# A change to a kernel

A Trainium2 kernel in raw Bass. Each change is traced through the code before it is run; then its result is given, and at the end why.

## The inputs

From the reference program:

~~~python
D_MODEL = 1024
BATCH = 1
SEQ = 512
DEPTH = 2
N_MIXERS = 2
N_LAYERS_A = (DEPTH + 1) // 2
N_LAYERS_B = DEPTH // 2
FOX_HEADS = 16
FOX_HEAD_DIM = D_MODEL // FOX_HEADS
Q_BLOCK = 128
FOX_IN = 4 * D_MODEL + FOX_HEADS
RET_HEADS = 4
RET_QK_DIM = D_MODEL // RET_HEADS
RET_V_DIM = 2 * D_MODEL // RET_HEADS
RET_CHUNK = 128
RET_IN = 2 * RET_HEADS * RET_QK_DIM + 2 * RET_HEADS * RET_V_DIM
N_GROUPS = 4
EXPERTS_PER_GROUP = 8
N_EXPERTS = N_GROUPS * EXPERTS_PER_GROUP
TOP_K = 2
EXPERT_FF = D_MODEL // 2
MOE_BLOCK = 128
EPS = 1e-6
NEG_INF = -1e30
ROPE_BASE = 10000.0
F32 = jnp.float32
GRID_W = 64
CTX_LEN = 256
ROPE_THETA = 10000.0
NORM_EPS = 1e-6
HEAD_DIM = 64
A_HEADS = 8
A_KV_HEADS = 2
A_WINDOW = 128
A_BLOCK = 128
B_HEADS = 8
B_Q_LORA = 384
B_KV_LORA = 256
B_NOPE = 64
B_ROPE = 32
B_V = 64
B_BLOCK = 128
C_HEADS = 16
C_KH = 8
C_KW = 16
A_WIDTH = A_HEADS * HEAD_DIM
A_KV_WIDTH = A_KV_HEADS * HEAD_DIM
B_WIDTH = B_HEADS * B_V
AB_MIX = A_WIDTH + B_WIDTH
def setup_inputs(seed=0):
    out = dict(first_inputs(seed))
    for name, value in second_inputs(seed + 1).items():
        if name != "x":
            out[name + "_2"] = value
    return out
def setup_inputs(seed=0):
    import zlib
    import numpy as np
    out = dict(_drawn_inputs(seed))
    spreads = {}
    factors = {'ret_gn_gain': 5.112,
     'norm_mix': 3.351,
     'router_group_b': 4.847,
     'router_expert_b': 5.041,
     'norm_final': 2.852,
     'ctx_2': 2.843,
     'ada_b_2': 7.329,
     'norm_g_2': 8.0,
     'a_sink_2': 8.0,
     'b_q_norm_g_2': 8.0,
     'b_w_uq_2': 4.763,
     'b_kv_norm_g_2': 8.0,
     'c_rpb_2': 7.887}
    for name, (base, spread) in spreads.items():
        noise = np.random.default_rng([zlib.crc32(name.encode()), seed]).standard_normal(out[name].shape)
        drawn = base * np.exp(spread * noise) if base else spread * noise
        out[name] = __import__('jax').numpy.asarray(drawn.astype(out[name].dtype))
    for name, factor in factors.items():
        out[name] = (out[name] * factor).astype(out[name].dtype)
    return out
~~~

## The kernel

This version passes the check below. Parts that the changes do not touch are left out, as marked.

~~~python
from contextlib import ExitStack
import numpy as np
import concourse.bass as bass
from concourse import mybir
F32 = mybir.dt.float32
U32 = mybir.dt.uint32
ALU = mybir.AluOpType
ACT = mybir.ActivationFunctionType
AXX = mybir.AxisListType.X
P = 128
D = 1024
KC = D // P
SEQ, CTX = 512, 256
NT, NCT = SEQ // P, CTX // P
# ... lines 15 to 93 left out
def build(nc, io):
    ctx = ExitStack()
    with ctx:
# ... lines 97 to 99 left out
        def sem(name):
            if name not in sems:
                sems[name] = ctx.enter_context(nc.semaphore(name))
            return sems[name]
        def dram(name, shape):
            return nc.dram_tensor(name, shape, F32, kind="Internal").ap()
        H = sb("H", [P, NT, D])
# ... lines 107 to 119 left out
        s2 = rt[:, 10, 0:64].rearrange("p (a b) -> p a b", a=4)
# ... lines 121 to 129 left out
        arena = sb("arena", [P, arena_f])
# ... lines 131 to 147 left out
        class Count:
            def __init__(self, name):
                self.sem, self.n = sem(name), 0
            def on(self, ins):
                self.n += 1
                ins.then_inc(self.sem, 1)
                return self.n
            def then(self, eng, ins):
                self.on(ins)
                eng.wait_ge(self.sem, self.n)
        dve_step = Count("dve_step")
        act_step = Count("act_step")
        w_ready = [sem(f"w_ready{i}") for i in range(RING)]
# ... lines 161 to 183 left out
        timeline = []
        done = {e: sem(f"done_{e}") for e in ("pe", "act", "dve", "pool")}
        class Stage:
            kind = None
            def __init__(self, tag):
# ... lines 189 to 191 left out
                timeline.append(self)
            def inline(self):
                timeline.remove(self)
                return self
            def s(self, name):
                return sem(f"{self.kind or self.tag}_{name}")
# ... lines 198 to 204 left out
            def pool(self, pool): pass
            def sp(self, sp): pass
        class Start(Stage):
# ... lines 208 to 222 left out
            def sp(self, sp):
                for t in range(NT):
                    sp.dma_start(H[:, t, :], io["x"][0, t * P:(t + 1) * P, :]).then_inc(self.s(f"rows{t}"), 16)
                    if t == 0:
                        sp.dma_start(cst[:, :], io["consts"]).then_inc(self.s("const"), 16)
        def clear_blocks(sp):
            sp.dma_start(HC[:, :, :], io["ctx_2"][0].rearrange("(t p) d -> p t d", p=P)).then_inc(sem("start_context"), 16)
            sp.wait_ge(sem("start_zero"), 1)
            for x, b0, b1 in ((xg_dram, SPARE // BR + NE, SPARE // BR + NE + EXTRA), (y_dram, 0, 2 * SEQ // BR + EXTRA)):
                x = x[b0 * BR:b1 * BR, :]
                n = x.shape[0] // P * P
                sp.dma_start(x[0:n].rearrange("(n p) d -> p n d", p=P),
                             Start.ZERO.unsqueeze(1).broadcast_to([P, n // P, D])).then_inc(sem("start_cleared"), 16)
                if n < x.shape[0]:
                    sp.dma_start(x[n:], Start.ZERO[0:x.shape[0] - n, :]).then_inc(sem("start_cleared"), 16)
        def blocks_cleared(eng):
            eng.wait_ge(sem("start_context"), 16)
            eng.wait_ge(sem("start_cleared"), 16 * 4)
# ... lines 241 to 314 left out
        class RawNorm(Stage):
# ... lines 316 to 324 left out
            def row(self, t):
                return H[:, t, :]
# ... lines 327 to 381 left out
            def act(self, act):
                even = range(0, NT, 2)
                for t in even:
                    i = act.activation(self.junks[0], H[:, t, :], ACT.Square, accum_out=st[:, 0, t:t + 1])
# ... lines 386 to 391 left out
            def dve(self, dve):
                for t in range(1, NT, 2):
                    dve_step.then(dve, dve.tensor_tensor_reduce(self.junks[1], H[:, t, :], H[:, t, :], 1.0, 0.0,
# ... lines 395 to 401 left out
        class FirstNorm(RawNorm):
            def act(self, act):
                for t in range(0, NT, 2):
                    act.wait_ge(sem(f"start_rows{t}"), 16)
                super().act(act)
            def dve(self, dve):
                for t in range(1, NT, 2):
                    dve.wait_ge(sem(f"start_rows{t}"), 16)
                dve.wait_ge(sem("start_const"), 16)
                super().dve(dve)
            def rows_there(self, pe, g):
                if g == 0:
                    pe.wait_ge(sem("start_const"), 16)
                for t in (2 * g, 2 * g + 1):
                    pe.wait_ge(sem(f"start_rows{t}"), 16)
        class Products(Stage):
# ... lines 418 to 423 left out
            def behind(self, norm):
                self.gate = norm.quarters()
                self.slack |= {(e, other): 1 for e in ("pe", "pool") for other in ("pe", "dve", "act")}
# ... lines 427 to 492 left out
            def pool(self, pool):
                self.drains(pool, "p")
# ... lines 495 to 665 left out
        class OutProj(Stage):
# ... lines 667 to 684 left out
            def row(self, t):
                return H[:, t, :] if t < NT else HC[:, t - NT, :]
# ... lines 687 to 729 left out
            def pool(self, pool):
                if self.layer is None:
                    return
                for n, (t, half) in enumerate(self.jobs()):
                    dst = self.row(t)[:, half * BANK:(half + 1) * BANK]
                    pool.wait_ge(self.s("added"), self.at("added") + n + 1)
                    pool.tensor_tensor(dst, self.tmp[:, n % 2, :], dst, ALU.add).then_inc(self.s("summed"), 1)
# ... lines 737 to 899 left out
        def seven_proj(tag, halves, w, layer):
# ... lines 901 to 920 left out
            for b in range(2):
# ... lines 922 to 932 left out
                def add(s, m, made, b=b):
                    dst = H[:, 2 * s:2 * s + 2, BANK * b + 256 * m:BANK * b + 256 * (m + 1)]
# ... lines 935 to 939 left out
        class LastProj(OutProj):
            Y, G, JUNK = region(4096, NT, D), region(8192, D), region(9216, D)
            def act(self, act):
                act.dma_start(self.G, io["final_g_2"].partition_broadcast(P)).then_inc(sem("last_gain"), 16)
                super().act(act)
                for t in range(NT):
                    act.wait_ge(self.s("summed"), self.at("summed") + 2 * t + 2)
                    if t:
                        act.wait_ge(sem("last_squared"), t)
                    act.activation(self.JUNK, H[:, t, :], ACT.Square, accum_out=st[:, 0, t:t + 1]).then_inc(sem("last_squared"), 1)
            def sp(self, sp):
                Weights.load(sp, self.unit)
                for t in range(NT):
                    sp.wait_ge(sem("last_made"), t + 1)
                    sp.dma_start(io["out"][0, t * P:(t + 1) * P, :], self.Y[:, t, :]).then_inc(sem("last_stored"), 16)
                sp.wait_ge(sem("last_stored"), 16 * NT)
            def made(self, dve, t):
                ms, tmp, y, r = (st[:, j, t:t + 1] for j in range(4))
                dve.wait_ge(sem("last_squared"), t + 1)
                dve_step.then(dve, dve.tensor_scalar(ms, ms, 1.0 / D, EPS, ALU.mult, ALU.add))
                root_of(dve, ms, y, tmp, r)
                dve.scalar_tensor_tensor(self.Y[:, t, :], H[:, t, :], r, self.G, ALU.mult, ALU.mult).then_inc(sem("last_made"), 1)
            def between(self, dve, n):
                if n == 0:
                    dve.wait_ge(sem("last_gain"), 16)
# ... lines 965 to 972 left out
        def route_weights(pool, layer):
            for dst, src in ((wr[:, :, 0:N_GROUPS], io["router_group_w"][layer].rearrange("(c p) g -> p c g", p=P)),
# ... lines 975 to 977 left out
                pool.dma_start(dst, src).then_inc(sem("route_loaded"), 16)
        class RouteProj(OutProj):
# ... lines 980 to 986 left out
            def r(self, name):
                return sem(f"route_{name}")
# ... lines 989 to 992 left out
            def pool(self, pool):
                pool.wait_ge(*self.n("loaded", 64))
                if self.l == 0:
                    blocks_cleared(pool)
                pool.wait_ge(*self.n("kept", 16 * 2))
                pool.wait_ge(*self.n("listed", 1))
                pool.memset(XT[:, :, :].rearrange("p c n -> p (c n)")[:, 0:2 * D], 0.0).then_inc(self.r("lists"), 1)
                pool.wait_ge(*self.n("lists", 2))
                self.experts.rows(pool, 1)
            def turn(self, pe, t):
# ... lines 1003 to 1005 left out
                for half in range(2):
                    for c in range(4):
                        i = pe.transpose(bank(self.free(half))[:, c * P:(c + 1) * P], H[:, t, (4 * half + c) * P:(4 * half + c + 1) * P], ident)
# ... lines 1009 to 1063 left out
            def first_rows(self, pe, t, c0, c1):
                pe.wait_ge(*self.n("first", t // 2 + 1))
                for c in range(c0, c1):
                    i = pe.matmul(psum[:, self.bank0 * BANK + c * P:self.bank0 * BANK + (c + 1) * P], H[:, t, c * P:(c + 1) * P],
# ... lines 1068 to 1078 left out
            def act(self, act):
                def square(t):
                    act.wait_ge(self.s("added"), self.at("added") + 2 * t + 2)
                    i = act.activation(self.rows[:, t, :], H[:, t, :], ACT.Square, accum_out=st[:, 0, t:t + 1])
# ... lines 1083 to 1089 left out
                def scale(g):
                    act.wait_ge(*self.n("rstd", g + 1))
                    act.wait_ge(*self.n("squared", 2 * g + 2))
                    for t in range(2 * g, 2 * g + 2):
                        act.activation(self.rows[:, t, :], H[:, t, :], ACT.Copy, scale=st[:, 3, t:t + 1]).then_inc(self.r("rowed"), 1)
# ... lines 1095 to 1203 left out
            def dve(self, dve):
                def step(i):
                    dve_step.then(dve, i)
                def add(n):
                    t, half = self.jobs()[n]
                    dst = H[:, t, half * BANK:(half + 1) * BANK]
# ... lines 1210 to 1308 left out
        class ContextWeights:
            units, value, per, freed = [], [], [0, 0], {}
            loaded = [sem("context_w0"), sem("context_w1")]
# ... lines 1312 to 1348 left out
        class ContextLane(Stage):
# ... lines 1350 to 1369 left out
            def norm_act(self, act, rows, junk):
                act_step.then(act, act.activation(junk, HC[:, 0, :], ACT.Square, accum_out=s2[:, 0, 0:1]))
                act.activation(junk, HC[:, 1, :], ACT.Square, accum_out=s2[:, 0, 1:2]).then_inc(self.norm.s("squares"), 1)
                act.wait_ge(*self.norm.till("rstd", 1))
                act.activation(rows[:, 0, :], HC[:, 0, :], ACT.Copy, scale=s2[:, 3, 0:1]).then_inc(self.norm.s("rows_a"), 1)
# ... lines 1375 to 1382 left out
            def norm_dve(self, dve, rows):
                ms, y, t, r = (s2[:, j, 0:2] for j in (0, 1, 2, 3))
# ... lines 1385 to 1388 left out
                dve.tensor_scalar(rows[:, 1, :], HC[:, 1, :], s2[:, 3, 1:2], None, ALU.mult).then_inc(self.norm.s("rows_v"), 1)
# ... lines 1390 to 1408 left out
        class ContextMixing(ContextLane):
# ... lines 1410 to 1492 left out
            def lora_act(self, act):
                self.latent.all_taken(act)
                for t in range(NCT):
                    act_step.then(act, act.activation(self.LJUNK, self.CQ[t], ACT.Square, accum_out=s2[:, 0, 4 + t:5 + t]))
                    i = act.activation(self.LJUNK[:, 0:KV_LORA], self.CKV[:, t, :], ACT.Square, accum_out=s2[:, 0, 6 + t:7 + t])
# ... lines 1498 to 1501 left out
                for t in range(NCT):
                    act.activation(self.CKV[:, t, :], self.CKV[:, t, :], ACT.Copy, scale=s2[:, 3, 6 + t:7 + t]).then_inc(self.lora.s("rows_a"), 1)
# ... lines 1504 to 1513 left out
            def lora_dve(self, dve):
                dve.wait_ge(*self.lora.till("squares", 1))
                for j, width in ((4, Q_LORA), (6, KV_LORA)):
                    ms = s2[:, 0, j:j + 2]
                    dve_step.then(dve, dve.tensor_scalar(ms, ms, 1.0 / width, EPS, ALU.mult, ALU.add))
                root_of(dve, *(s2[:, j, 4:8] for j in (0, 1, 2, 3)))
                dve.nop().then_inc(self.lora.s("rstd"), 1)
                for t in range(NCT):
                    dve.tensor_scalar(self.CQ[t], self.CQ[t], s2[:, 3, 4 + t:5 + t], None, ALU.mult).then_inc(self.lora.s("rows_v"), 1)
# ... lines 1523 to 1709 left out
            def stored(self, act):
                act.wait_ge(self.s("kept"), 16 * 7)
        class ContextValues(ContextLane):
# ... lines 1713 to 1762 left out
            def act(self, act, e, part):
# ... lines 1764 to 1774 left out
                if e == 16:
                    act.wait_ge(*self.norm.till("rows_a", 1))
                    act.dma_start(HC[:, 0, :], io["norm_final"].partition_broadcast(P)).then_inc(sem("second_gain"), 16)
# ... lines 1778 to 1799 left out
            def stored(self, act):
                act.wait_ge(self.s("kept"), 32)
        class Experts(Stage):
# ... lines 1803 to 1808 left out
            def __init__(self, tag, layer, after, route, lane):
                super().__init__(tag)
                self.lane = lane
# ... lines 1812 to 1834 left out
            def s(self, name):
                return sem(f"{self.tag if name[:2] == 'x_' else self.kind}_{name}")
# ... lines 1837 to 1855 left out
            def sp(self, sp):
# ... lines 1857 to 1872 left out
                for e in (NE - LATE - 2, NE - LATE - 1):
                    sp.wait_ge(*self.stored(e))
# ... lines 1875 to 1893 left out
            def result(self, pool, e):
                pool.wait_ge(self.s("y"), self.at("y") + e + 1)
                at = bass.IndirectOffsetOnAxis(ap=lists[:, e:e + 1], axis=0)
                pool.indirect_dma_start(self.y_halves, at, self.Y[e % 2], None, bounds_check=4 * SEQ - 1, oob_is_err=False)\
                    .then_inc(self.s(f"stored{e % 2}"), 16)
            def stored(self, e):
                name = f"stored{e % 2}"
                return self.s(name), self.at(name) + 16 * (e // 2 + 1)
# ... lines 1902 to 1930 left out
            def pe(self, pe):
# ... lines 1932 to 1943 left out
                for e in range(NE):
# ... lines 1945 to 1957 left out
                    self.lane.pe(pe, e, 0)
                    pe.wait_ge(self.s("h"), self.at("h") + e + 1)
                    self.turn_h(pe).then_inc(self.s("h_turned"), 1)
                    self.lane.pe(pe, e, 1)
# ... lines 1962 to 2007 left out
            def collect_early(self, dve):
                for t in range(NT):
                    dve.wait_ge(self.s(f"got{t}"), self.at(f"got{t}") + 16)
                    for k in range(2):
                        i = dve.scalar_tensor_tensor(H[:, t, :], self.YG[:, t, k, :], self.route.EARLY_GATES[:, k, t:t + 1], H[:, t, :],
# ... lines 2013 to 2015 left out
            def late_sum(self, dve, t):
                dve.wait_ge(self.s("late_weighed"), self.at("late_weighed") + t + 1)
                dve.tensor_tensor(H[:, t, :], psum[:, self.SUMS[t] * BANK:(self.SUMS[t] + 2) * BANK], H[:, t, :], ALU.add)\
# ... lines 2019 to 2034 left out
            def dve(self, dve):
                for e in range(NE):
# ... lines 2037 to 2042 left out
                    self.lane.dve(dve, e, 0)
# ... lines 2044 to 2047 left out
                    self.lane.dve(dve, e, 1)
# ... lines 2049 to 2065 left out
            def act(self, act):
                def result(e):
                    act.wait_ge(self.s("downed"), self.at("downed") + e + 1)
                    if e >= 2:
                        act.wait_ge(*self.stored(e - 2))
                    act.activation(self.Y[e % 2], bank(5), ACT.Copy).then_inc(self.s("y"), 1)
                for e in range(NE):
# ... lines 2073 to 2076 left out
                    self.lane.act(act, e, 0)
                    self.lane.act(act, e, 1)
# ... lines 2079 to 2082 left out
                for half in range(2):
                    act.wait_ge(*self.stored(NE - LATE - 2 + half))
                    act.activation(self.Y[half], bank(self.LATE_BANKS[half]), ACT.Copy).then_inc(self.s("y"), 1)
                self.lane.finished(act)
# ... lines 2087 to 2100 left out
            def pool(self, pool):
                self.lane.first_weights(pool)
                for e in range(NE):
                    if e % 2 and e // 2 + 2 < NE // 2:
                        pool.wait_ge(self.s("turned"), self.at("turned") + e // 2 + 1)
                        self.rows(pool, e // 2 + 2)
                    if 0 < e <= NE - LATE:
                        self.result(pool, e - 1)
                    self.lane.next_weights(pool, e)
                self.lane.weights_used(pool)
                n = pool.value_load(ovn[0:1, 0:1], min_val=0, max_val=EXTRA)
                with pool.If(n > 0):
                    pool.dma_start(self.route.rows, x_dram.rearrange("(p t) d -> p t d", t=NT)).then_inc(self.s("x_scattered"), 16)
                    pool.wait_ge(self.s("x_scattered"), 16)
                    for t in range(NT):
                        for k in range(2):
                            pool.indirect_dma_start(xg_dram, bass.IndirectOffsetOnAxis(ap=top8i[:, 1, t, k:k + 1], axis=0),
                                                    self.route.rows[:, t, :], None).then_inc(self.s("x_scattered"), 16)
                    pool.wait_ge(self.s("x_scattered"), 16 * (2 * NT + 1))
                    pool.wait_ge(self.s("x_done"), 1)
                    pool.wait_ge(*self.summed(NT))
                    for n, (t, k) in enumerate((t, k) for t in range(NT) for k in range(2)):
                        late = bass.IndirectOffsetOnAxis(ap=didx[:, k, t:t + 1], axis=0)
                        row = self.route.rows[:, n % 4, :]
                        pool.indirect_dma_start(row, None, y_dram, late, bounds_check=2 * SEQ + EXTRA * BR - 1, oob_is_err=False)\
                            .then_inc(self.s("x_scattered"), 16)
                        pool.wait_ge(self.s("x_scattered"), 16 * (2 * NT + 1 + n + 1))
                        pool.tensor_scalar(row, row, self.route.OVER_GATES[:, k, t:t + 1], None, ALU.mult).then_inc(self.s("x_done"), 1)
                        pool.wait_ge(self.s("x_done"), 2 * n + 2)
                        pool.tensor_tensor(H[:, t, :], row, H[:, t, :], ALU.add).then_inc(self.s("x_done"), 1)
                        pool.wait_ge(self.s("x_done"), 2 * n + 3)
        class CombineNorm(RawNorm):
            JUNK = region(3 * NT * D, D)
            def __init__(self, tag, experts):
                super().__init__(tag, gain_cols(V_MIX + KC), diag=2 * NT * D)
                self.experts, self.lane = experts, experts.lane
                self.slack = {(e, other): 1 for e in ("pe", "dve", "act") for other in ("pe", "dve", "act")}
            def totals(self):
                return dict(super().totals(), squares=NT)
            def rows_there(self, pe, g):
                pe.wait_ge(*self.experts.summed(2 * g + 2))
            def act(self, act):
                for t in range(NT):
                    act.wait_ge(*self.experts.summed(t + 1))
                    if t:
                        act.wait_ge(self.s("squares"), self.at("squares") + t)
                    act.activation(self.JUNK, H[:, t, :], ACT.Square, accum_out=st[:, 0, t:t + 1]).then_inc(self.s("squares"), 1)
                self.take_turned(act)
                self.lane.stored(act)
            def dve(self, dve):
                ms, t_, y, r = (st[:, j, 0:NT] for j in range(4))
                dve.wait_ge(self.s("squares"), self.at("squares") + NT)
                dve_step.then(dve, dve.tensor_scalar(ms, ms, 1.0 / D, EPS, ALU.mult, ALU.add))
                root_of(dve, ms, y, t_, r)
                self.diagonals(dve, r)
                self.scale_columns(dve)
        class CombineNorms(RawNorm):
            Z = region(2 * NT * D, NT, D)
            G, JUNK = HC[:, 0, :], region(13312, D)
            one, two = slice(0, NT), slice(NT, 2 * NT)
            def __init__(self, tag, experts):
                super().__init__(tag, lambda c: amod[:, 0, c, 0:1], lambda c: modc[:, 0, c, 0:1], diag=NT * D)
                self.experts, self.lane = experts, experts.lane
                self.slack = {(e, other): 1 for e in ("pe", "dve", "act") for other in ("pe", "dve", "act")}
            def totals(self):
                return dict(super().totals(), squares=2 * NT, rows_v=NT)
            def row(self, t):
                return self.Z[:, t, :]
            def rows_there(self, pe, g):
                pe.wait_ge(self.s("rows_v"), self.at("rows_v") + 2 * g + 2)
            def act(self, act):
                for k in range(2):
                    for t in range(NT):
                        n = NT * k + t
                        act.wait_ge(*((self.s("rows_v"), self.at("rows_v") + t + 1) if k else self.experts.summed(t + 1)))
                        if n:
                            act.wait_ge(self.s("squares"), self.at("squares") + n)
                        act.activation(self.JUNK, (self.Z if k else H)[:, t, :], ACT.Square, accum_out=s2[:, 0, n:n + 1])\
                            .then_inc(self.s("squares"), 1)
                self.take_turned(act)
                self.add_shift(act)
                self.lane.stored(act)
            def dve(self, dve):
                dve.wait_ge(sem("second_gain"), 16)
                for t in range(NT):
                    dve.wait_ge(*self.experts.summed(t + 1))
                    dve.tensor_tensor(self.Z[:, t, :], H[:, t, :], self.G, ALU.mult).then_inc(self.s("rows_v"), 1)
                dve.wait_ge(self.s("squares"), self.at("squares") + 2 * NT)
                ms, both = s2[:, 0, self.one], s2[:, 0, self.two]
                dve_step.then(dve, dve.tensor_scalar(ms, ms, 1.0 / D, EPS, ALU.mult, ALU.add))
                dve_step.then(dve, dve.tensor_scalar(s2[:, 1, self.two], ms, EPS, None, ALU.mult))
                dve_step.then(dve, dve.scalar_tensor_tensor(both, both, 1.0 / D, s2[:, 1, self.two], ALU.mult, ALU.add))
                root_of(dve, both, s2[:, 2, self.two], s2[:, 1, self.two], s2[:, 3, self.one])
                self.diagonals(dve, s2[:, 3, self.one])
# ... lines 2195 to 2205 stand in the diff
                self.half, self.z, self.c, self.nc_, self.tmp, self.QT, self.KT = half, z, c, nc_, tmp, QT, KT
                self.us, self.lead = (), 0
            def ds(self, name):
                return sem(f"decay_{name}")
            def sp(self, sp):
                for u in self.us:
                    Weights.load(sp, u)
                if not self.half:
                    clear_blocks(sp)
            def pool(self, pool):
                self.pool_sums(pool)
                pool.memset(self.QT[64:66, :, :], 1.0).then_inc(self.ds("ones"), 1)
                pool.memset(self.KT[64:66, :, :], 1.0).then_inc(self.ds("ones"), 1)
                pool.wait_ge(self.ds("ones"), 2 * self.half + 2)
                if not self.half:
                    pool.wait_ge(self.ds("cum"), 1)
                for h in range(8):
                    g = 8 * self.half + h
                    pool.dma_start(self.QT[64:65, h, :], self.c[g:g + 1, :]).then_inc(self.ds("laid"), 16)
                    pool.dma_start(self.KT[65:66, h, :], self.nc_[g:g + 1, :]).then_inc(self.ds("laid"), 16)
                if self.half:
                    route_weights(pool, 0)
                pool.wait_ge(self.ds("laid"), 16 * 16 * (self.half + 1))
            def dve(self, dve):
                if not self.half:
                    self.drains(dve, "v", 0, self.lead)
                    z, c, tmp = self.z[0:FOX_H], self.c[0:FOX_H], self.tmp[0:FOX_H]
                    self.taken(dve, self.jobs[self.lead - 1])
                    dve.scalar_tensor_tensor(tmp, z, -1.0, z, ALU.mult, ALU.max).then_inc(self.ds("abs"), 1)
                    dve.wait_ge(self.ds("log"), 2)
                    dve_step.then(dve, dve.scalar_tensor_tensor(tmp, z, 0.0, tmp, ALU.min, ALU.subtract))
                    dve_step.then(dve, dve.memset(z, 1.0))
                    dve_step.then(dve, dve.tensor_tensor_scan(c, z, tmp, 0.0, ALU.mult, ALU.add))
                    dve.tensor_scalar(self.nc_[0:FOX_H], c, -1.0, None, ALU.mult).then_inc(self.ds("cum"), 1)
                self.drains(dve, "v", self.lead)
            def act(self, act):
                if not self.half:
                    tmp = self.tmp[0:FOX_H]
                    self.drains(act, "a", 0, self.lead)
                    act.wait_ge(self.ds("abs"), 1)
                    act.activation(tmp, tmp, ACT.Exp, scale=-1.0).then_inc(self.ds("log"), 1)
                    act.wait_ge(self.ds("log"), 1)
                    act.activation(tmp, tmp, ACT.Ln, bias=1.0).then_inc(self.ds("log"), 1)
                self.drains(act, "a", self.lead)
        def use_units(stage, *us):
            def sp(eng):
                for u in us:
                    Weights.load(eng, u)
            stage.sp = sp
        def loads(stage, *pairs):
            def pool(eng):
                for dst, src in pairs:
                    eng.dma_start(dst, src).then_inc(stage.s("small"), 16)
                stage.pool_sums(eng)
                eng.wait_ge(stage.s("small"), stage.at("small") + 16 * len(pairs))
            stage.pool = pool
# ... lines 2262 to 2270 stand in the diff
            def totals(self):
                return dict(super().totals(), fetched=16 * len(self.pairs))
        def gain_cols(at):
            return lambda c: cols[:, at + c:at + c + 1]
        M_ROWS = XT[:, 0, SEQ:SEQ + 2 * P].rearrange("p (a b) -> p a b", a=2)
        def modulation(p, unit, layer, q):
            x = M_ROWS[:, q % 2, :]
            def fill(pe, ps):
                w = Weights.view(unit, 0, KC, 512)
                for c in range(KC):
                    for g in range(4):
                        i = pe.matmul(ps[0][32 * g:32 * g + 32, 0:P], cmod[:, c, :], w[:, c, g * P:(g + 1) * P],
                                      start=(c == 0), stop=(c == KC - 1))
                return i
            rows = p.job("v", fill, lambda dve, ps: dve.tensor_copy(x, ps[0][:, 0:P]), units=(unit,), release=(1,))
            def take(dve, ps):
                b = adab[:, 24 * layer + 4 * q:24 * layer + 4 * q + 4].unsqueeze(2).broadcast_to([P, 4, 2])
                both = ps[0][:, 0:P].rearrange("p (g r) -> p g r", g=4)[:, :, 0:2]
                m = dve.tensor_tensor(modc[:, layer, 4 * q:4 * q + 4, :], both, b, ALU.add)
                if q != 3:
                    return m
                dve_step.then(dve, m)
                g = cols[:, V_NG + KC * layer:V_NG + KC * (layer + 1)].unsqueeze(2).broadcast_to([P, KC, 2])
                return dve.scalar_tensor_tensor(amod[:, layer], modc[:, layer, 8:16, :], 1.0, g, ALU.add, ALU.mult)
            return lambda: p.job("v", turn([x]), take, after=[rows])
        def fox():
            QT, KT = region(12288, 8, SEQ), region(16384, 8, SEQ)
            V, GT = region(20480, NT, 512), region(22528, 4, SEQ)
            c, nc_, z, tmp = (region(24576 + 512 * i, SEQ) for i in range(4))
            bf = rt[:, 11, 16:17]
            norm = FirstNorm("n0", gain_cols(V_MIX))
            norm.slack = {(e, other): 1 for e in ("pe", "act", "dve", "pool") for other in done}
            w = io["fox_w_in"][0]
            def small(pool):
                pool.dma_start(wr[:, :, 0:FOX_H], w[:, 4 * D:4 * D + FOX_H].rearrange("(c p) g -> p c g", p=P)).then_inc(sem("forget_w"), 16)
                pool.dma_start(bf[0:FOX_H], io["fox_b_f"][0].unsqueeze(1)).then_inc(sem("forget_w"), 16)
                pool.wait_ge(sem("forget_w"), 32)
            norm.pool = small
            quads = [region(1024 * a, 4, 256) for a in range(6)]
            sevens = Sevens(quads[0:4], quads[4], quads[5])
            for g in range(2):
                p = FoxProducts(f"fox{g}", g, z, c, nc_, tmp, QT, KT)
                us, ms = [], []
                for i in range(4):
                    us.append(Weights.add((0, KC, 512, w[:, D * i + 512 * g:D * i + 512 * (g + 1)])))
                    if i < 3:
                        ms.append(Weights.add((0, KC, 512, io["ada_w_2"][0][:, 512 * (3 * g + i):512 * (3 * g + i + 1)])))
                p.us = [u for pair in zip(us, ms) for u in pair] + us[3:]
                if not g:
                    p.behind(norm)
                sevens.begin(p).weight_sums(us[0], tokens=True, eng="v" if g else "p")
                def forget(p=p):
                    def fill(pe, ps):
                        pe.wait_ge(*p.gate[3])
                        for k in range(KC):
                            i = pe.matmul(ps[0][0:FOX_H, :], wr[:, k, 0:FOX_H], XT[:, k, 0:SEQ], start=(k == 0), stop=(k == KC - 1))
                        return i
                    p.job("v", fill, lambda eng, ps: eng.tensor_scalar(z[0:FOX_H], ps[0][0:FOX_H, :], bf[0:FOX_H], None, ALU.add))
                    p.lead = len(p.jobs)
                for i, (dst, scale) in enumerate(((QT, DH ** -0.5), (KT, None))):
                    def out(s, m, dst=dst):
                        return [(dst[0:64, 4 * m + hh:4 * m + hh + 3:2, 256 * s:256 * (s + 1)], lambda x, hh=hh: x[64 * hh:64 * (hh + 1)])
                                for hh in range(2)]
                    sevens.unit(us[i], False, out, scale=scale, then=lambda u=us[i + 1]: sevens.weight_sums(u), lead=(i == 0),
                                early=forget if i == g == 0 else None)
                    if i:
                        turned()
                    turned = modulation(p, ms[i], 0, 3 * g + i)
# ... lines 2339 to 2351 left out
        def place(tag):
            return next(k for k, stage in enumerate(timeline) if stage.tag == tag)
# ... lines 2354 to 2358 left out
        def moe(layer, after):
            route = next(stage for stage in timeline if stage.tag == ("fo1", "ro3")[layer])
            lane = ContextValues("late", 1) if layer else ContextMixing("early", 0)
            experts = Experts(f"ex{layer}", layer, after, route, lane.inline())
# ... lines 2363 to 2425 left out
            def pool(self, pool):
                for i in range(NT):
                    pool.wait_ge(self.s("normed"), self.at("normed") + i + 1)
                    pool.tensor_tensor(R_Y[:, i, :], R_Y[:, i, :], R_G[:, i, :], ALU.mult).then_inc(self.s("gated"), 1)
# ... lines 2430 to 2436 left out
        def retention():
# ... lines 2438 to 2459 left out
            for h in range(RET_H):
# ... lines 2461 to 2470 left out
                if h == 0:
                    loads(p, (R_ROT, io["rot"]), (R_DEC, io["decay"]))
                    sevens.split += (qk[0],)
                    p.behind(next(x for x in timeline if x.tag == "cb0"))
                    sevens.begin(p).weight_sums(qk[0], tokens=True, eng="p")
                    queries_keys(p, qk[0], (p.s("small"), p.at("small") + 32), lambda: sevens.weight_sums(uv), True)
                else:
                    sevens.begin(p).weight_sums(uv)
                if last:
                    p.pool = lambda pool: route_weights(pool, 1)
                if modulated:
                    turned = modulation(p, m0, 1, 0)
                sevens.unit(uv, True, whole(R_V), then=lambda: sevens.weight_sums(ug), lead=(h > 0))
                if modulated:
                    turned()
                    turned = modulation(p, m1, 1, 1)
                sevens.unit(ug, True, whole(R_G), func=ACT.Silu)
                if modulated:
                    turned()
                    modulation(p, m2, 1, 2)()
                inner = Products(f"rq{h}", width=4).inline()
                if not last:
                    qk = qk_unit(h + 1)
                    use_units(inner, qk)
                    sevens.split += (qk,)
                    sevens.begin(inner).weight_sums(qk)
                    lead = len(inner.jobs)
                    queries_keys(inner, qk)
                    first = sevens.middle
                else:
                    lead = 0
                    ms = [modulation_unit(3 + i) for i in range(3)]
                    use_units(inner, *ms)
                    turned = None
                    for i, m in enumerate(ms):
                        then = modulation(inner, m, 1, 3 + i)
                        if turned:
                            turned()
                        turned = then
                    turned()
                    first = len(inner.jobs)
                r = Retain(f"rn{h}", h, inner, lead, first)
                u = Weights.add((0, 4, D, io["ret_w_out"][0][512 * h:512 * (h + 1), :]))
                where = dict(bank0=4, ready=r.laid())
                o = RouteProj("ro3", 1, u, 4, R_YT, **where) if last else OutProj(f"ro{h}", u, 4, R_YT, NT, **where)
                o.slack = {("pe", "dve"): 1}
                use_units(o, u)
        def mod_norms(layer):
            RawNorm(f"m{layer}", lambda c: amod[:, layer, c, 0:1], lambda c: modc[:, layer, c, 0:1], diag=18432)
        def tok_T(p, us, at, k, n, cs, x, dst, take_of, eng, ctx_too=True, release=False):
            p.job(eng, mm_T(us, at, k, n, cs, x, 0, SEQ), take_of(dst[:, 0:SEQ]), units=(us,),
                  release=(1,) if release and not ctx_too else ())
            if ctx_too:
                p.job(eng, mm_T(us, at, k, n, cs, x, SEQ, CTX), take_of(dst[:, SEQ:SEQ + CTX]), units=(us,),
                      release=(1,) if release else ())
        ZT_A, ZT_B = region(9216, 4, SEQ), region(24000, 4, SEQ)
        def mixer_a():
            QT, KT = region(12288, 8, SEQ), region(18432, 2, SEQ)
            V, ZT = region(19968, NTA, P), ZT_A
            QR, KR, TMP = region(0, NT, 512), region(2048, NT, P), region(2560, 4, 256)
            QSUM = region(17408, 2, 256)
            w = io["ab_in_w_2"][0]
            sevens = Sevens([region(3584 + 1024 * a, 4, 256) for a in range(4)], region(20736, 4, 256), region(21760, 4, 256))
            p = FetchingProducts("pa")
            p.pairs = *((KT[DH:P, g, 0:CTX], context_k_a[g * DH:(g + 1) * DH, :]) for g in range(2)), (V[:, NT:NTA, :], context_v_a)
            uq = Weights.add((0, KC, 512, w[:, 0:512]))
            uk = Weights.add((0, KC, 256, w[:, 512:768]))
# ... lines 2538 to 2544 stand in the diff
                    pend.pop(0)()
            def turn_pairs(dve, s, m, sums, plus):
                if plus is not None:
                    dve_step.then(dve, dve.tensor_tensor(QSUM, sums, plus, ALU.add))
                    sums = QSUM
                pairs = lambda x: x.rearrange("p t (h i two) -> p t h i two", h=4, two=2)
                tab = lambda at: cst[:, at + 64 * s:at + 64 * (s + 1)].rearrange("p (t i) -> p t i", t=2).unsqueeze(2).broadcast_to([P, 2, 4, 32])
                tmp = [TMP[:, j, :].rearrange("p (t h i) -> p t h i", t=2, h=4) for j in range(4)]
                x, dst = pairs(sums), pairs(QR[:, 2 * s:2 * s + 2, 256 * m:256 * (m + 1)])
                dve.tensor_tensor(tmp[0], x[:, :, :, :, 0], tab(C_COSA), ALU.mult)
                dve.tensor_tensor(tmp[1], x[:, :, :, :, 1], tab(C_SINA), ALU.mult)
                dve.tensor_tensor(tmp[2], x[:, :, :, :, 0], tab(C_SINA), ALU.mult)
                dve_step.then(dve, dve.tensor_tensor(tmp[3], x[:, :, :, :, 1], tab(C_COSA), ALU.mult))
                dve.tensor_tensor(dst[:, :, :, :, 0], tmp[0], tmp[1], ALU.subtract)
                return dve.tensor_tensor(dst[:, :, :, :, 1], tmp[2], tmp[3], ALU.add)
            quarters = {}
            sevens.begin(p).weight_sums(uq, tokens=True, eng="p")
            sevens.unit(uq, True, hook=turn_pairs, post=lambda s, m, job: quarters.update({(s, m): job}),
                        then=lambda: sevens.weight_sums(uz), lead=True)
            for t in range(NT):
                def later(t=t):
                    def take(eng, ps):
                        for half in range(2):
                            for hh in range(2):
                                src = ps[0][hh * DH:(hh + 1) * DH, :].rearrange("p (c t) -> p c t", c=4)
                                i = eng.activation(QT[half * DH:(half + 1) * DH, hh:8:2, t * P:(t + 1) * P],
                                                   src, ACT.Copy, scale=DH ** -0.5)
                        return i
                    return p.job("a", turn([QR[:, t, c * P:(c + 1) * P] for c in range(4)]), take,
                                 after=[quarters[t // 2, 0], quarters[t // 2, 1]])
                pend.append(later)
            for t in range(NT):
                cos = cst[:, C_COSA + 32 * t:C_COSA + 32 * (t + 1)]
                sin = cst[:, C_SINA + 32 * t:C_SINA + 32 * (t + 1)]
                kr = KR[:, t, :]
                def take(dve, ps, t=t, kr=kr, cos=cos, sin=sin):
                    dve.tensor_copy(V[:, t, :], ps[0][:, P:2 * P])
                    return rope_rows(kr.rearrange("p (h i two) -> p h i two", h=2, two=2),
                                     lambda ps: ps[0][:, 0:P].rearrange("p (h i two) -> p h i two", h=2, two=2),
                                     cos, sin, 2, 32, [TMP[:, j, 0:64].rearrange("p (h i) -> p h i", h=2) for j in range(4)])(dve, ps)
                made = p.job("v", mm_R(uk, 0, KC, 256, 0, 256, XT, t), take, units=(uk,), release=(1,) if t == NT - 1 else (), scratch=True)
                def later(t=t, kr=kr, made=made):
                    def take(act, ps):
                        for g in range(2):
                            i = act.activation(KT[0:DH, g, t * P:(t + 1) * P], ps[0][g * DH:(g + 1) * DH, 0:P], ACT.Copy)
                        return i
                    return p.job("a", turn([kr]), take, after=[made])
                pend.append(later)
                flush(NT)
            def rows_scaled(eng):
                eng.wait_ge(*p.till("fetched", 16 * len(p.pairs)))
            sevens.unit(uz, False, turned_whole(ZT), func=ACT.Silu, when=rows_scaled)
            flush(0)
            near = lambda i: [k for k in (i + 1, i - 1) if 0 <= k < NT]
            edge = lambda i: 384 - len(near(i)) * P
            def scores(h, i):
                q, g = QT[:, h, i * P:(i + 1) * P], h // 4
                k = lambda j: KT[0:DH, g, j * P:(j + 1) * P]
                return [(512, 768, q[DH:P], KT[DH:P, g, 0:CTX]),
                        *((edge(i) + j * P, edge(i) + (j + 1) * P, q[0:DH], k(n)) for j, n in enumerate([*near(i), i]))]
            def masks(i):
                at = C_CAUSAL if i < NT - 1 else C_ANTI
                return edge(i), cst[:, at:at + 384 - edge(i)]
            Sinks("aa", 8, NT, lambda i: (edge(i), 769), scores, lambda i: [*near(i), i, NT, NT + 1],
                  lambda h, kt: V[:, kt, (h // 4) * DH:(h // 4 + 1) * DH], lambda q: ZT[:, q, 0:SEQ], add=masks)
        class LoraNorms(Stage):
# ... lines 2611 to 2621 left out
            def act(self, act):
                for i, (k, t) in enumerate(self.items):
                    rows, dst, at, width = self.sides[k]
                    self.p.taken(act, self.p.latents[k][t])
                    ins = act.activation(self.JUNK[:, 0:width], rows[:, t, :], ACT.Square, accum_out=s2[:, 0, i:i + 1])
# ... lines 2627 to 2636 left out
            def dve(self, dve):
                for k in range(2):
                    rows, dst, at, width = self.sides[k]
                    w = slice(NT * k, NT * (k + 1))
                    ms, y0, y, r = (s2[:, j, w] for j in range(4))
# ... lines 2642 to 2644 left out
                    for t in range(NT):
                        dve.tensor_scalar(rows[:, t, :], rows[:, t, :], s2[:, 3, NT * k + t:NT * k + t + 1], None, ALU.mult)\
# ... lines 2647 to 2661 left out
        class LoraProducts(Products):
            norms, latents, rest = None, None, 0
            def pe(self, pe):
                super().pe(pe)
                self.norms.pe(pe)
            def act(self, act):
                self.drains(act, "a", 0, self.rest)
                self.norms.act(act)
                self.drains(act, "a", self.rest)
                self.norms.out_act(act)
            def dve(self, dve):
                self.drains(dve, "v", 0, self.rest)
                self.norms.dve(dve)
                self.drains(dve, "v", self.rest)
                self.norms.out_dve(dve)
        def mixer_b():
# ... lines 2678 to 2710 left out
            p.norms = LoraNorms("bn", p, ((CQ, cqT, V_BQ, Q_LORA), (CKV, ckvT, V_BKV, KV_LORA))).inline()
# ... lines 2712 to 2776 left out
            def pool(self, pool):
                for pair in range(1, self.heads // 2 - 1):
                    pool.wait_ge(self.s("max"), self.at("max") + 2 * NT * pair)
                    for h in range(2 * pair + 2, 2 * pair + 4):
                        self.load(pool, h)
                    self.band(pool, range(2 * pair + 2, 2 * pair + 4))
# ... lines 2783 to 2790 left out
            def pool(self, pool):
                for h in range(4):
                    self.neighbours.load(pool, h)
                super().pool(pool)
                self.neighbours.band(pool, range(4))
        def mixer_c():
            w = io["c_in_w_2"][0]
            sevens = Sevens([region(18432 + 1024 * a, 4, 256) for a in range(4)], region(0, 4, 256), region(1024, 4, 256))
            for g in range(2):
# ... lines 2800 to 2822 left out
                if not g:
                    p.behind(next(x for x in timeline if x.tag == "m1"))
# ... lines 2825 to 2848 left out
        n_stage = len(timeline)
        def run(eng, what):
            for k, stage in enumerate(timeline):
# ... lines 2852 to 2858 left out
        def _(sp):
            for stage in timeline:
# ... lines 2861 to 2887 left out
~~~

## The check

Each version is built for the chip and then run in the instruction-level simulator with its race detector on. The run must end, and the outputs must be finite and agree with the reference within bounds. A version can fail by a data race, a semaphore race, a deadlock, NaN or inf, wrong values, a read of memory that it has not written, or a refusal by the build. The simulator fills memory that was never written with NaN and refuses most reads of bytes that still belong to an earlier tile.

## Change 1, to the kernel above

~~~diff
--- before.py
+++ after.py
@@ -2195,11 +2195,11 @@
                 root_of(dve, ms, s2[:, 2, self.one], s2[:, 3, self.two], s2[:, 1, self.one])
                 dve.nop().then_inc(sem("first_root"), 1)
                 self.scale_columns(dve)
-            def pool(self, pool):
-                self.lane.stored(pool)
+            def scale_rows(self, pool):
                 pool.wait_ge(sem("first_root"), 1)
                 for t in range(NT):
-                    pool.tensor_scalar(H[:, t, :], self.Z[:, t, :], s2[:, 1, t:t + 1], None, ALU.mult)
+                    pool.tensor_scalar(H[:, t, :], self.Z[:, t, :], s2[:, 1, t:t + 1], None, ALU.mult).then_inc(sem("first_root"), 1)
+                pool.wait_ge(sem("first_root"), NT + 1)
         class FoxProducts(Products):
             def __init__(self, tag, half, z, c, nc_, tmp, QT, KT):
                 super().__init__(tag)
@@ -2262,9 +2262,14 @@
             stage.small = 16 * len(pairs)
         class FetchingProducts(Products):
             pairs = ()
+            norms = None
             def pool(self, pool):
+                if self.norms:
+                    self.norms.lane.stored(pool)
                 self.pool_sums(pool)
                 pool.wait_ge(done["act"], place(self.tag))
+                if self.norms:
+                    self.norms.scale_rows(pool)
                 for dst, src in self.pairs:
                     pool.dma_start(dst, src).then_inc(self.s("fetched"), 16)
                 pool.wait_ge(*self.till("fetched", 16 * len(self.pairs)))
@@ -2538,7 +2543,8 @@
             uz = Weights.add((0, KC, 512, w[:, 768:1280]))
             use_units(p, uq, uk, uz)
             p.slack = {(e, "pool"): 1 for e in ("pe", "act", "dve")}
-            p.behind(next(x for x in timeline if x.tag == "cb1"))
+            p.norms = next(x for x in timeline if x.tag == "cb1")
+            p.behind(p.norms)
             pend = []
             def flush(n):
                 while len(pend) > n:
~~~

### Trace

1. The diff by hunk.
 - CombineNorms: `pool` becomes `scale_rows`. The `self.lane.stored(pool)` wait leaves it, each of the four `tensor_scalar`s gains `then_inc(sem("first_root"), 1)`, and a wait for NT + 1 = 5 is added. It touches H, Z, `s2[:, 1, 0:4]` and `first_root`.
 - FetchingProducts: a new `norms` attribute. Its `pool` now runs `lane.stored`, `pool_sums`, the wait on `done["act"]`, `scale_rows`, and then the fetches.
 - mixer_a: `p.norms` is the stage tagged `cb1`, and `p.behind(p.norms)` names the same stage as before.

2. What does Pool now do in cb1? CombineNorms has no `pool` of its own, so it falls to its bases, where the printed one is `def pool(self, pool): pass` in Stage. The body of RawNorm is partly left out. Two waits left this place, the lane's `kept` and `first_root` >= 1. Both reappear in pa's `pool`, the first at its head and the second inside `scale_rows`.

3. Names. `p.norms.lane` is set by `self.experts, self.lane = experts, experts.lane`. ContextValues.stored is `act.wait_ge(self.s("kept"), 32)` and takes whichever engine it is given. LoraProducts also has an attribute called `norms`, but it derives from Products and not from FetchingProducts, so its LoraNorms never reaches the new branch.

4. Semaphore `first_root`, by hand. DVE's `dve.nop().then_inc(sem("first_root"), 1)` brings it to 1. Pool waits for 1, and then its rows t = 0, 1, 2, 3 bring it to 2, 3, 4, 5, and Pool waits for 5. Can a Pool increment satisfy the wait for 1? No: all four are issued after that wait. The wait for 5 needs every increment, so no subset meets it. No other printed line waits on this name.

5. Is the root in SBUF when the nop increments? Without a wait on that work or a drain before it, a nop does not show that earlier engine work has completed. `root_of` ends with the result `s2[:, 1, self.one]`, and its body is left out. The diff does not alter this pair of lines, and scaling now starts later than before. The order therefore depends on nothing new.

6. H. Before Pool overwrites `H[:, t, :]`, its readers in cb1 are ACT's squares with k = 0 and DVE's `self.Z[:, t, :] = H * G`. DVE waits for `squares` + 2 * NT, eight increments, before computing the root, so all the squares have completed. ACT's k = 1 squares wait on `rows_v`, so the Z products have completed too. PE reads Z through `row`. Every read of H thus precedes `first_root`, and `pool.wait_ge(done["act"], place(self.tag))` stands in front as well.

7. Z now has to live into pa. Z is region(8192, 4, 1024), floats 8192 to 12287. The pa buffers are:
 - QR 0–2047, KR 2048–2559, TMP 2560–3583
 - the four sevens buffers 3584–7679
 - QT 12288–16383, QSUM 17408–17919, KT from 18432, V from 19968
 - the last two sevens buffers 20736–22783
 - ZT_A 9216–11263

 Only ZT_A falls on Z. Could a drain of `uz` write ZT before Pool has read Z? That unit is given `when=rows_scaled`, which waits for all of `fetched`. The fetches are issued after the wait for 5, and that wait shows the four reads of Z complete. This closes on increments attached to the engine instructions, which the Trainium skill says fire at completion.

8. `pool_sums` now runs before `first_root` instead of after it. What could it disturb? It writes sevens buffers. The cb1 accesses that used to precede it are JUNK at 13312–14335, Z at 8192–12287, H, HC, s2, and the diagonals from 4096. JUNK and Z lie outside the sevens buffers. The diagonals lie on the first buffers, 3584–7679.

9. The diagonals, followed further. They are written by DVE before the nop, but PE reads them afterwards, and `first_root` never ordered PE's reads. Any Pool write to those floats had to be ordered by something else even before the change. `behind` gives `self.gate = norm.quarters()`, and a token quarter depends on what PE makes from those diagonals, so a write gated by quarters follows the diagonal writes as well. The body of `pool_sums` is left out; nothing printed shows an ungated write there.

10. Leftovers of ex1 beneath the sums. `behind` gives Pool slack 1 toward PE, DVE and ACT. By its name that lets Pool enter pa one stage early, past ex1 but not past cb1, though the lines that apply it in `run` are left out. DMAs that still store the lane's results out of SBUF are the remaining danger, and for those `self.norms.lane.stored(pool)` stands ahead of `pool_sums`. The removed wait is therefore restored where it is first needed. It also covers the later reads of `context_k_c` and `context_v_c`.

11. Deadlock? Pool in pa waits for the lane's stores, the weights, ACT's finish of cb1 and `first_root`. Printed cb1 code on ACT and DVE waits on `summed`, `squares`, `rows_v`, `second_gain` and the lane's stores; none comes from Pool in cb1 or pa. In pa, of the drains only those of `uz` wait for `fetched`, and they follow the uq and uk products. The fetches already stood behind `first_root`, `pool_sums` and `done["act"]`, and DVE brings `first_root` to 1 without Pool. No cycle appears.

12. Later readers of H and writers of s2. `seven_proj` adds into H, after the attention stage. The slack line `(e, "pool"): 1` in mixer_a belongs to pa. The `uz` outputs needed by attention themselves wait for `fetched`, which follows the scaled rows. LoraNorms rewrites `s2[:, 1, ...]` in mixer_b, after mixer_a's use of ZT. No printed pa line writes s2.

13. Legality. `pool.tensor_scalar` has SBUF operands only, with the same shapes as before; GpSimd touches no PSUM. No space is added. The wait for 5 stands between Pool's `tensor_scalar`s and its fetch DMAs.

14. Weighing. The riskiest new access is Pool's late read of Z against ZT_A at 9216–11263, closed by `rows_scaled` behind `fetched` behind the wait for 5. Next is the earlier start of `pool_sums`, covered by `lane.stored` at the head as far as the printed lines show. No certain fault was found, so the forecast is a pass, with residual doubt over the unprinted `pool_sums` and `run`.

Verdict before the run: it passes the check (chance of passing: 86 in 100).

### Result

The version passed the check.

## Why change 1 passed

A near version failed with a data race:

~~~text
RaceCondition: Single-core race (core 0)
WRITE(arena) without proper synchronization with prior op READ(arena) which is Pool instruction #200, but this WRITE is only synchronized with Pool instructions through #194.
Prior Instruction I-23142 :  PL TensorScalarPtr out=[dt.float32@H_set+1024:[[4096, 128], [1, 1024]]] in=[dt.float32@arena_set+9216:[[26624, 128], [1, 1024]], dt.float32@rt_set+1297:[[1536, 128], [1, 1]]] op0=AluOpType.mult reverse0=False op1=AluOpType.bypass reverse1=False apply_transpose=False is_tensor_scalar_addr=False is_scalar_tensor_tensor=False is_tensor_tensor_scan=False negate_second_output=False 
[cut]
~~~

From that version to this one:

~~~diff
--- before.py
+++ after.py
@@ -2199,5 +2199,6 @@
                 pool.wait_ge(sem("first_root"), 1)
                 for t in range(NT):
-                    pool.tensor_scalar(H[:, t, :], self.Z[:, t, :], s2[:, 1, t:t + 1], None, ALU.mult)
+                    pool.tensor_scalar(H[:, t, :], self.Z[:, t, :], s2[:, 1, t:t + 1], None, ALU.mult).then_inc(sem("first_root"), 1)
+                pool.wait_ge(sem("first_root"), NT + 1)
         class FoxProducts(Products):
             def __init__(self, tag, half, z, c, nc_, tmp, QT, KT):
@@ -2268,8 +2269,8 @@
                 self.pool_sums(pool)
                 pool.wait_ge(done["act"], place(self.tag))
+                if self.norms:
+                    self.norms.scale_rows(pool)
                 for dst, src in self.pairs:
                     pool.dma_start(dst, src).then_inc(self.s("fetched"), 16)
-                if self.norms:
-                    self.norms.scale_rows(pool)
                 pool.wait_ge(*self.till("fetched", 16 * len(self.pairs)))
             def totals(self):
~~~

The easiest place to break is Pool's late read of `self.Z`. `scale_rows` now runs inside stage pa, whose `ZT_A` (arena floats 9216 to 11263) covers Z rows 1 and 2 (9216 to 11263). The drains of `uz` write ZT after `rows_scaled`, which waits for all of `fetched`.

In this version the four `tensor_scalar`s increment `first_root`, Pool waits for `NT + 1` = 5, and only then issues the fetch DMAs. A full `fetched` count therefore implies that the four reads of Z are complete.

The near version issued the fetches first, ran `scale_rows` after them, and gave the rows no increment. Its message names Pool instruction #200, a `TensorScalarPtr` reading `arena_set+9216` and writing `H_set+1024`: row t = 1. The later arena WRITE was synchronized with Pool only through #194. The writer is cut off; it is likely a `uz` drain into ZT. `fetched` could fill while the scaling was still running.

The deciding rule, that a write needs a synchronization covering the earlier read, comes from the message; that the increment on the compute instruction marks its completion comes from the PSUM page. Whether the completion wait alone or the reorder alone would do is not run.

The trace in hindsight. The forecast was right. Step 7 decided it: it found ZT_A over Z and the chain from the wait for 5 through `fetched` to `rows_scaled`. Its regions recount correctly: Z 8192 to 12287, ZT_A 9216 to 11263, sevens buffers 3584 to 7679 and 20736 to 22783. Steps 8 to 10 rested on the left-out `pool_sums` and `run`, and step 5 on the left-out `root_of`. The pass settles for the checker that the earlier `pool_sums` and the slack of 1 raise no race there; it settles nothing about the chip.

To carry over. When work moves into a later stage, list the new stage's buffers that overlap its operands, and check that the semaphore their writers wait on can fill only after the moved instructions have completed, not merely been issued.
